# A change to a kernel

A Trainium2 kernel in raw Bass. Each change is traced through the code before it is run; then its result is given, and at the end why.

## The inputs

From the reference program:

~~~python
D_MODEL = 1024
BATCH = 1
SEQ = 512
DEPTH = 2
MIX_WIDTH = D_MODEL
A_HEADS = 4
A_HEAD_DIM = MIX_WIDTH // 2 // A_HEADS
A_WIDTH = A_HEADS * A_HEAD_DIM
B_HEADS = 4
B_HEAD_DIM = MIX_WIDTH // 2 // B_HEADS
B_WIDTH = B_HEADS * B_HEAD_DIM
IN_AB = A_WIDTH + 2 * B_WIDTH
CONV_WIDTH = 31
POOL_WINDOWS = (2, 4, 8, 16)
C_GROUPS = len(POOL_WINDOWS)
C_GROUP_DIM = D_MODEL // C_GROUPS
D_FF = int(math.ceil((8 * D_MODEL / 3) / 256) * 256)
N_EVEN = (DEPTH + 1) // 2
N_ODD = DEPTH // 2
RMS_EPS = 1e-6
LN_EPS = 1e-5
GRID_W = 64
CTX_LEN = 256
N_MIXERS = 2
BLOCK = 128
WINDOW = 128
HEAD_DIM = 64
A_HEADS_2 = D_MODEL // HEAD_DIM
A_KV_HEADS = max(1, A_HEADS_2 // 8)
B_HEADS_2 = D_MODEL // (2 * HEAD_DIM)
D_FF_2 = 4 * D_MODEL
N_MOD = 6
ROPE_BASE = 10000.0
SUBLN_EPS = 1e-5
NEG_INF = -1e30
DEEPNORM_ALPHA = (2 * DEPTH) ** 0.25
DEEPNORM_BETA = (8 * DEPTH) ** -0.25
N_A_LAYERS = (DEPTH + 1) // 2
N_B_LAYERS = DEPTH // 2
_drawn_inputs = setup_inputs
def setup_inputs(seed=0):
    out = dict(first_inputs(seed))
    for name, value in second_inputs(seed + 1).items():
        if name != "x":
            out[name + "_2"] = value
    return out
def setup_inputs(seed=0):
    import zlib
    import numpy as np
    out = dict(_drawn_inputs(seed))
    spreads = {}
    factors = {'conv_b': 3.7,
     'conv_ln_b': 7.282,
     'ctx_2': 3.409,
     'b_ada_2': 3.13,
     'a_wq_2': 5.403,
     'a_wk_2': 5.316,
     'a_sink_2': 8.0,
     'b_lq1_2': 64.0,
     'b_lk1_2': 64.0,
     'b_lq2_2': 8.0,
     'b_lk2_2': 64.0,
     'b_subln_g_2': 8.0}
    for name, (base, spread) in spreads.items():
        noise = np.random.default_rng([zlib.crc32(name.encode()), seed]).standard_normal(out[name].shape)
        drawn = base * np.exp(spread * noise) if base else spread * noise
        out[name] = __import__('jax').numpy.asarray(drawn.astype(out[name].dtype))
    for name, factor in factors.items():
        out[name] = (out[name] * factor).astype(out[name].dtype)
    return out
~~~

## The kernel

This version passes the check below. Parts that the changes do not touch are left out, as marked.

~~~python
import math
from contextlib import ExitStack
import numpy as np
import concourse.bass as bass
import concourse.mybir as mybir
F32 = mybir.dt.float32
F32R = mybir.dt.float32r
BF16 = mybir.dt.bfloat16
ALU = mybir.AluOpType
ACT = mybir.ActivationFunctionType
AX_X = mybir.AxisListType.X
P = 128
D = 1024
KT = D // P
T = 512
C = 256
TT = T + C
BLK = 2048
HALF = BLK // 2
RING = 3
QT = T // P
NTT = TT // P
DH = 64
# ... lines 24 to 27 left out
PADP = 8
HPAD = T + 2 * PADP
# ... lines 30 to 56 left out
B_WIN = 0
B_WOUT = B_WIN + 6
FF_BLOCKS = 5 * FF_IT + 2
B_FF = [B_WOUT + 4, B_WOUT + 4 + FF_BLOCKS + 1]
B_POOL = B_FF[0] + FF_BLOCKS
B_KV = B_FF[1] + FF_BLOCKS
B_WQA = B_KV + 2
B_WOA = B_WQA + 4
ML_BLOCKS = 2 * ML_IT
B_ML0 = B_WOA + 4
# ... lines 67 to 73 left out
for _name, _w in [
    ("mix_g", 2 * KT), ("ffn_g", 2 * KT), ("conv_w", 4 * TAPS), ("conv_b", 4), ("conv_ln_g", 4), ("conv_ln_b", 4),
# ... lines 76 to 82 left out
def build(nc, ins, out):
    ctx = ExitStack()
    with ctx:
# ... lines 86 to 94 left out
        norms = ["n1", "n2", "n3", "n4", "n5", "l1", "l2", "l3", "l4"]
        tiles = {n: KT for n in norms}
        share("sq", tiles)
# ... lines 98 to 100 left out
        share("y", {n: KT for n in norms if n not in ("n3", "n5")})
        for signal in ("hi", "out"):
            share(signal, {n: KT for n in norms if n not in ("n3", "l4")})
# ... lines 104 to 121 left out
        def sem(name):
            name = shared.get(name, (name, 0))[0]
            if name not in sems:
                sems[name] = ctx.enter_context(nc.semaphore(name))
            return sems[name]
        def when(name, count):
            return sem(name), count + shared.get(name, (name, 0))[1]
# ... lines 129 to 131 left out
        Ahi = sb("Ahi", [P, KT, TT], F32R)
        Ahi_at = nc.sbuf_base - 4 * KT * TT
        Alo = sb("Alo", [P, KT, TT], F32R)
        whi = sb("whi", [P, RING, BLK], F32R)
        raw = sb("raw", [P, RING, BLK])
        wlo = nc.alloc_sbuf_tensor_at("wlo", [P, RING, BLK], F32R, offset=nc.sbuf_base - 4 * RING * BLK)
        tmp = sb("tmp", [P, 4, TT])
# ... lines 139 to 183 left out
        hp, at = carve(0, KT, HPAD)
        pa, at = carve(at, 2, HPAD)
        pb, at = carve(at, 2, HPAD)
        assert at <= H_END
        icnt, at = carve(MODIN_END, 4, T)
# ... lines 189 to 196 left out
        vT = tmp[:, 1, :]
        kh, kl = std_r, rstd_r
        probA = [tmp[:, i, 0:641] for i in (2, 3, 0, 1)]
# ... lines 200 to 209 left out
        qs = [q01[:, 0, :], q01[:, 1, :], q23[:, 0, :], q23[:, 1, :], *(Ahi[:, 4 + h, :] for h in range(4))]
        rot = tmp[:, 0:2, :]
        swapB = tmp[:, 2:4, 0:T]
        probB = [tmp[:, 0, :], tmp[:, 2, :], std[:, :]]
        probB2 = [tmp[:, 1, :], tmp[:, 3, :]]
# ... lines 215 to 236 left out
        def mod(layer, which, k, src):
            return modT[:, layer, which * KT + k, src:src + 1]
        block = ctx.enter_context(nc.Block())
        @block.sync
        def _(sp):
            def load_small(name, dst):
                sp.dma_start(dst, ins[name]).then_inc(sem("small"), 16)
# ... lines 244 to 249 left out
            for b in range(RING):
                for half in range(2):
                    load(b, b, half)
            load_small("sel4", sel4[:, :])
            load_small("csd", csd)
            load_small("fmap", fmap)
            sp.dma_start(dft.rearrange("p a b c -> p (a b c)"), ins["dft"]).then_inc(sem("dft"), 16)
            sp.dma_start(ident[:, :], ins["ident"]).then_inc(sem("tables"), 16)
            sp.dma_start(X[:, :, T:TT], ins["ctxT"]).then_inc(sem("tables"), 16)
            with sp.Fori(1, N_BLOCKS // RING) as i:
                for s in range(RING):
                    for half in range(2):
                        sp.wait_ge(*when("w_used", 2 * RING * i + (2 * (s - RING) + half + 1)))
                        load(RING * i + s, s, half)
            for b in range(N_BLOCKS // RING * RING, N_BLOCKS):
                for half in range(2):
                    sp.wait_ge(*when("w_used", 2 * (b - RING) + half + 1))
                    load(b, b % RING, half)
            for h in range(2):
                sp.wait_ge(*when("l4_res", 4 * h + 4))
                sp.dma_start(out[:, 4 * h:4 * h + 4, :], X[:, 4 * h:4 * h + 4, 0:T]).then_inc(sem("stored"), 16)
            sp.wait_ge(*when("stored", 32))
        @block.gpsimd
        def _(pool):
            def split(s, half, loaded, nth):
                part = slice(half * HALF, (half + 1) * HALF)
                pool.wait_ge(*when(f"raw{s}{half}", loaded))
                pool.sem_inc(sem("w_turn"), 1)
                pool.tensor_scalar(whi[:, s, part], raw[:, s, part], 1.0, 1.0, ALU.mult, ALU.mult).then_inc(sem("w_hi"), 1)
                pool.wait_ge(*when("w_hi", nth))
                pool.tensor_tensor(wlo[:, s, part], raw[:, s, part], whi[:, s, part], ALU.subtract).then_inc(sem("w_split"), 1)
            def split_rings(first, end):
                with pool.Fori(first, end) as i:
# ... lines 283 to 289 stand in the diff
                    pool.wait_ge(*when("denA", N_UNITS * g + u + 1))
                    pool.sem_inc(sem("pool_turn"), 1)
                    prob = probA[u % 4][:, 0:len(keys(n)) * P]
                    pool.tensor_scalar(prob, prob, sm[:, u % 8, 2:3], 1.0, ALU.mult, ALU.mult).then_inc(sem("pA"), 1)
            split_rings(-(-B_WOA // RING), N_BLOCKS // RING)
            for b in range(N_BLOCKS // RING * RING, N_BLOCKS):
                for half in range(2):
                    split(b % RING, half, 16 * (b // RING) + 16, 2 * b + half + 1)
        @block.tensor
        def _(pe):
            def product(dst, cols, b, off, rhs, k, kn):
                mm = None
                for w, part in ((whi, 0), (whi, 1), (wlo, 0)):
                    for c, (c0, n) in enumerate(cols):
                        mm = pe.matmul(dst[c], w[:, b % RING, off:off + P], rhs(k, part, c0, n),
                                       start=(k == 0 and w is whi and part == 0), stop=(k == kn - 1 and w is wlo))
                return mm
            def a_rhs(k, part, c0, n):
                return (Ahi, Alo)[part][:, k, c0:c0 + n]
            def h_rhs(slot):
                return lambda k, part, c0, n: (hhi, hlo)[part][:, slot, k, c0:c0 + n]
            def columns(name, blocks, cols, dsts, ready=None):
                for k in range(KT):
                    if ready:
                        pe.wait_ge(*when(ready, k + 1))
                    for n, (b, at) in enumerate(blocks):
                        if k % 4 == 0:
                            pe.wait_ge(*when("w_split", 2 * b + (k // 4 + 1)))
                        for j in range(2):
                            mm = product(dsts[2 * n + j], cols, at, k * 256 + j * P, a_rhs, k, KT)
                            if j == 0 and k == KT - 1:
                                mm.then_inc(sem(name), 1)
# ... lines 322 to 325 left out
            def column_sums(name, bank, cols, src, src_ready):
                for k in range(KT):
                    pe.wait_ge(*when(src_ready, k + 1))
                    for c, (c0, n) in enumerate(cols):
                        mm = pe.matmul(ps[:, bank + c, 0:n], ones[:, :], src(k)[:, c0:c0 + n],
                                       start=(k == 0), stop=(k == KT - 1))
                    mm.then_inc(sem(name), 1)
            def squares(k):
                return tmp[:, k % 4, :]
# ... lines 335 to 346 left out
            def dense(name, b0, cols, ready, first_two=True):
                slots = 8 // len(cols)
                dst = [[ps[:, (j % slots) * len(cols) + c, 0:n] for c, (_, n) in enumerate(cols)] for j in range(8)]
                blocks = [(b0 + i, b0 + i) for i in range(4)]
                for i in ((0, 2, 3) if ready else range(4)):
# ... lines 352 to 354 left out
                    columns(f"{name}_done", blocks[i:i + 1 + both], cols, dst[2 * i:], ready if both else None)
# ... lines 356 to 358 left out
            win = [(B_WIN + i, B_WIN + i) for i in range(6)]
            banks = [[ps[:, j, :]] for j in range(8)]
            columns("win_done", win[0:2], X_ONLY, banks[0:4], "n1_out")
            columns("win_done", win[2:3], X_ONLY, banks[4:6])
            columns("win_done", win[3:4], X_ONLY, banks[6:8])
            pe.wait_ge(*when("u", 2))
            columns("win_done", win[4:5], X_ONLY, banks[0:2])
            columns("win_done", win[5:6], X_ONLY, banks[2:4])
# ... lines 367 to 395 left out
            for h in range(4):
# ... lines 397 to 399 left out
                pe.matmul(ps[:, h, :], ones[:, :], tmp[:, h, 0:T], start=True, stop=True).then_inc(sem("cvar"), 1)
            pe.wait_ge(*when("cstd", 4))
            dense("wout", B_WOUT, X_ONLY, "mix_out")
            def ada(b, slot, e):
                for k in range(KT):
                    if k % 4 == 0:
                        pe.wait_ge(*when("w_split", 2 * b + (k // 4 + 1)))
# ... lines 407 to 417 left out
            def down_job(name, i, b, at, m, rhs, cols, slots):
                if m % 4 == 0:
                    pe.wait_ge(*when("w_split", 2 * b + (m // 4 + 1)))
                pe.wait_ge(*when(f"{name}_dfree", 8 * i + (m + 9 - slots)))
                dst = [ps[:, 4 + len(cols) * (m % slots) + c, 0:n] for c, (_, n) in enumerate(cols)]
                for k in range(2):
                    mm = product(dst, cols, at, m // 4 * HALF + k * 512 + m % 4 * P, rhs, k, 2)
                mm.then_inc(sem("w_used" if m % 4 == 3 else f"{name}_down"), 1)
            def swiglu(f, name, ready):
                B0 = B_FF[f]
                def up(i, b, at):
                    for part in range(2):
                        ada(b + 2 * part, (at + 2 * part) % RING, part)
                        pe.wait_ge(*when(f"{name}_silu" if part == 0 else f"{name}_mul", 2 * i))
                        columns(f"{name}_up", [(b + 2 * part + 1, at + 2 * part + 1)], X_ONLY, banks[2 * part:2 * part + 2])
                    ada_select(name, i + 1)
                def down(i, b, at, slot):
                    pe.wait_ge(*when(f"{name}_h", 2 * i + 2))
                    for m in range(KT):
                        down_job(name, i, b, at, m, h_rhs(slot), X_ONLY, 2)
                for e in range(2):
                    ada(B0 + e, (B0 + e) % RING, e)
                columns(f"{name}_up", [(B0 + 2, B0 + 2), (B0 + 3, B0 + 3)], X_ONLY, banks[0:4], ready)
                ada_select(name, 1)
                def step(i, b, at, s):
                    pe.wait_ge(*when(f"{name}_ada", i + 1))
                    up(i + 1, b, at)
                    down(i, b + 4, at + 4, s)
                with pe.Fori(0, FF_IT // 3) as p:
                    for s in range(3):
                        at = B0 + 4 + 5 * s
                        step(3 * p + s, 15 * p + at, at, s)
                for i in range(FF_IT // 3 * 3, FF_IT - 1):
                    b = B0 + 4 + 5 * i
                    step(i, b, b, i % 3)
                i = FF_IT - 1
                b = B0 + 4 + 5 * i
                pe.wait_ge(*when(f"{name}_ada", i + 1))
                for e in range(2):
                    ada(b + e, (b + e) % RING, e)
                ada_select(name, i + 2)
                down(i, b + 2, b + 2, i % 3)
            rms("n2")
            pe.wait_ge(*when("c4", 3))
            swiglu(0, "ff0", "n2_out")
            rms("n3")
# ... lines 464 to 470 stand in the diff
                        pe.wait_ge(*when("pool_evac", j - 3))
                    for k in range(2):
                        mm = product([ps[:, 4 + j % 4, :]], X_ONLY, B_POOL, g // 2 * HALF + k * 512 + g % 2 * 256 + m * P,
                                     lambda k, part, c0, n: a_rhs(2 * g + k, part, c0, n), k, 2)
                    mm.then_inc(sem("w_used" if j % 4 == 3 else "pool_done"), 1)
            rms("n4")
            swiglu(1, "ff1", "n4_out")
            rms("n5")
            columns("kvA_done", [(B_KV, B_KV)], X_CTX, [[ps[:, 4, :], ps[:, 5, 0:C]], [ps[:, 6, :], ps[:, 7, 0:C]]], "n5_out")
            pe.wait_ge(*when("w_split", 2 * B_KV + 4))
            for k in range(KT):
                mm = product([ps[:, 0, :], ps[:, 1, 0:C]], X_CTX, B_KV + 1, k * 256, a_rhs, k, KT)
            mm.then_inc(sem("w_used"), 2)
            pe.wait_ge(*when("kvA_evac", 3))
            for t in range(NTT):
                mm = pe.transpose(psf[:, 4 * 512 + t * P:4 * 512 + (t + 1) * P], vT[:, t * P:(t + 1) * P], ident[:, :])
            mm.then_inc(sem("vA_done"), 1)
            pe.wait_ge(*when("vA", 1))
            dense("qA", B_WQA, X_CTX, None)
            def window_scores(u, g, e, h, n):
                q = qs[4 * e + h][:, n * P:(n + 1) * P]
                mid = 2 * (u % 2) * 512 + 512
                first, last = window(n)
                if last > first:
                    a = mid - (last - first) * P
                    ends = [k for k in (first, last - 1) if k != n]
                    for part in (kh, kl):
                        pe.matmul(psf[:, a:mid], q, part[:, first * P:last * P], start=(part is kh), stop=False,
                                  skip_group_check=True)
                    for k in ends:
                        at = a + (k - first) * P
# ... lines 502 to 550 left out
            dense("woA", B_WOA, X_CTX, "OA_split")
# ... lines 552 to 592 left out
            with pe.Fori(0, 4) as st:
                pe.wait_ge(*when("oB", 2 * st + 1))
                job = 0
                for which in range(2):
                    pe.wait_ge(*when("w_split", 6 * st + 2 * (B_QKV + which + 1)))
# ... lines 598 to 606 left out
                def values_of(t):
                    pe.wait_ge(*when("vB", 6 * st + t + 1))
                    for k in range(KT):
                        for a, w in ((Ahi, whi), (Alo, whi), (Ahi, wlo)):
                            mm = pe.matmul(ps[:, 6 + t % 2, 0:256], a[:, k, t * P:(t + 1) * P],
                                           w[:, (B_QKV + 2) % RING, k * 256:(k + 1) * 256],
                                           start=(k == 0 and a is Ahi and w is whi), stop=(k == KT - 1 and w is wlo))
                    done(mm, "vB_done", t == NTT - 1)
                pe.wait_ge(*when("w_split", 6 * st + 2 * (B_QKV + 3)))
# ... lines 616 to 640 left out
            for h in range(8):
                pe.wait_ge(*when("oB_sq", h + 1))
                for t in range(QT):
                    mm = pe.matmul(ps[:, 4, h * QT + t:h * QT + t + 1], tmp[:, h % 4, t * P:(t + 1) * P], ones[:, 0:1],
# ... lines 645 to 659 left out
        def _(act):
            def copy(dst, src, scale=1.0):
                return act.activation(dst, src, ACT.Copy, scale=scale)
            def norm_squares(name, src, ready, before, each, width):
                for k in range(KT):
# ... lines 665 to 670 left out
                    act.activation(tmp[:, k % 4, 0:width], src[:, k, 0:width], ACT.Square).then_inc(sem(f"{name}_sq"), 1)
# ... lines 672 to 676 left out
            def split_hi(name, src, ready, each, width):
                for k in range(KT):
                    act.wait_ge(*when(ready, each * (k + 1)))
                    copy(Ahi[:, k, 0:width], src(k)).then_inc(sem(f"{name}_hi"), 1)
            def normed(k):
                return tmp[:, k % 4, 0:T]
# ... lines 683 to 687 left out
            def split_hi_modulated(name, use, cols):
                for k in range(KT):
                    act.wait_ge(*when(f"{name}_m", len(cols) * (k + 1)))
                    for c, (c0, n) in enumerate(cols):
                        mm = act.activation(Ahi[:, k, c0:c0 + n], modin[:, k % 2, c0:c0 + n], ACT.Identity, bias=s2[:, use, k, c:c + 1])
                    mm.then_inc(sem(f"{name}_hi"), 1)
            def layernorm(name, cols, bank, use):
                width = sum(n for _, n in cols)
                norm_squares(name, X, f"{name}_d", 0, len(cols), width)
# ... lines 697 to 699 left out
                for k in range(KT):
                    act.wait_ge(*when(f"{name}_y", k + 1))
                    bias = v("ln2_b", KT + k) if use is None else rb[:, use, k:k + 1]
                    act.activation(X[:, k, 0:width], X[:, k, 0:width], ACT.Identity, bias=bias).then_inc(sem(f"{name}_res"), 1)
# ... lines 704 to 707 left out
            for t, j in enumerate((2, 3, 6, 7)):
# ... lines 709 to 712 left out
                act.activation(tmp[:, t, 0:T], ps[:, j, :], ACT.Sigmoid).then_inc(sem("sig"), 1)
# ... lines 714 to 729 left out
            def fourier_out(h):
                act.wait_ge(*when("y_done", h + 1))
                copy(Ahi[:, h, 0:T], ps[:, h, :]).then_inc(sem("mix_hi"), 1)
# ... lines 733 to 743 left out
            for h in range(4):
                act.wait_ge(*when("cd", h + 1))
                act.activation(tmp[:, h, 0:T], conv[:, h, :], ACT.Square).then_inc(sem("csq"), 1)
# ... lines 747 to 749 left out
            for h in range(4):
                act.wait_ge(*when("cy", h + 1))
                act.activation(tmp[:, h, 0:T], conv[:, h, :], ACT.Silu, bias=v("conv_ln_b", h)).then_inc(sem("csilu"), 1)
            for h in range(4):
                act.wait_ge(*when("csilu", h + 1))
                copy(Ahi[:, 4 + h, 0:T], tmp[:, h, 0:T]).then_inc(sem("mix_hi"), 1)
            def swiglu(f, name):
                B0 = B_FF[f]
                def rows(b_a, gap):
                    for e in range(2):
                        act.wait_ge(*block_used(b_a + gap * e))
                        copy(arow[:, e, :], ps[0:4, 6 + e, 0:256]).then_inc(sem(f"{name}_arow"), 1)
                def step(i, b, slot, first):
                    rows(b, 1 if first else 2)
                    for j in range(2):
                        if j:
                            act.wait_ge(*block_used(b + 2 if first else b + 1))
                        else:
                            act.wait_ge(*when(f"{name}_up", 2 * i + 1))
                        if not first:
                            act.wait_ge(*when(f"{name}_mul", 2 * i + j - 1))
                        act.activation(tmp[:, 2 + j, 0:T], ps[:, j, :], ACT.Silu).then_inc(sem(f"{name}_silu"), 1)
                    for j in range(2):
                        act.wait_ge(*when(f"{name}_mul", 2 * i + j + 1))
                        copy(hhi[:, slot, j, 0:T], tmp[:, j, 0:T]).then_inc(sem(f"{name}_hi"), 1)
                step(0, B0, 0, True)
                with act.Fori(0, FF_IT // 3) as p:
                    for s in range(3):
                        step(3 * p + s + 1, 15 * p + (B0 + 4 + 5 * s), (s + 1) % 3, False)
                for i in range(FF_IT // 3 * 3 + 1, FF_IT):
                    step(i, B0 + 5 * i - 1, i % 3, False)
                rows(B0 + 4 + 5 * (FF_IT - 1), 1)
            rms("n2", 0, "wout_evac", 0)
            act.dma_start(icnt.rearrange("p a b -> p (a b)"), ins["icnt"]).then_inc(sem("icnt"), 16)
            swiglu(0, "ff0")
            rms("n3", 0, "ff0_dfree", 8 * FF_IT, split=False)
# ... lines 786 to 791 stand in the diff
            swiglu(1, "ff1")
            rms("n5", 0, "ff1_dfree", 8 * FF_IT, split=False)
            split_hi_modulated("n5", 0, X_CTX)
            def swap_halves(swap, slot, src, scale):
                for q in range(4):
                    mm = copy(swap[32 * q:32 * q + 32, slot, :], src[32 * (q ^ 1):32 * (q ^ 1) + 32, :], scale)
                return mm
            act.wait_ge(*when("tables", 16 * 5))
            copy(maskb[:, 0, :], ident[:, :]).then_inc(sem("maskb"), 1)
            copy(maskb[:, 1:3, :], masks).then_inc(sem("maskb"), 1)
            for j in range(2):
                if j:
                    act.wait_ge(*block_used(B_KV))
                else:
                    act.wait_ge(*when("kvA_done", 1))
                bank = 4 + 2 * j
                copy(kd[:, j, T:TT], ps[:, bank + 1, 0:C])
                swap_halves(swapA, j, ps[:, bank, :], 1.0).then_inc(sem("kvA_swap"), 1)
            act.wait_ge(*block_used(B_KV + 1))
            copy(vT[:, 0:T], ps[:, 0, :])
            copy(vT[:, T:TT], ps[:, 1, 0:C]).then_inc(sem("kvA_evac"), 1)
            for j in range(8):
                if j % 2:
                    act.wait_ge(*block_used(B_WQA + j // 2))
                else:
                    act.wait_ge(*when("qA_done", j // 2 + 1))
                bank = 2 * (j % 4)
                copy(O[:, j, T:TT], ps[:, bank + 1, 0:C], SCALE)
                if j < 2:
                    act.wait_ge(*when("kvA_evac", 3))
                else:
                    act.wait_ge(*when("qA_evac", j - 1))
# ... lines 824 to 860 left out
            for k in range(KT):
                if k == 0:
                    act.wait_ge(*when("oA", 25))
                copy(Ahi[:, k, :], O[:, k, :]).then_inc(sem("OA_hi"), 1)
            layernorm("l1", X_CTX, 2, 1)
            def mlp(l, name, cols):
                B0 = B_ML[l]
                width = sum(n for _, n in cols)
                def step(i, b_u, slot, first):
                    for j in range(2):
# ... lines 871 to 876 left out
                        for c, (c0, n) in enumerate(cols):
                            mm = act.activation(tmp[:, 2 + j, c0:c0 + n], ps[:, j * len(cols) + c, 0:n], ACT.Relu)
                        mm.then_inc(sem(f"{name}_relu"), 1)
                    for j in range(2):
                        act.wait_ge(*when(f"{name}_mul", 2 * i + j + 1))
                        copy(hhi[:, slot, j, 0:width], tmp[:, j, 0:width]).then_inc(sem(f"{name}_hi"), 1)
# ... lines 883 to 891 left out
            with act.Fori(0, 4) as st:
                b = 3 * st + B_QKV
                def swapped(src, scale, nth):
                    act.wait_ge(*when("qkB", 4 * st + nth + 1))
                    swap_halves(swapB, nth % 2, src, scale).then_inc(sem("swB"), 1)
# ... lines 897 to 956 left out
            for h in range(8):
                act.wait_ge(*when("oB_t", 2 * h + 2))
                act.activation(tmp[:, h % 4, 0:T], tmp[:, h % 4, 0:T], ACT.Square).then_inc(sem("oB_sq"), 1)
            act.wait_ge(*when("oB_flag", 1))
            act.activation(hnorm[:, 1, :], ps[:, 4, 0:8 * QT], ACT.Sqrt, scale=1.0 / P, bias=epsr[:, 2:3]).then_inc(sem("oB_std"), 1)
            for h in range(8):
                act.wait_ge(*when("oB_n", h + 1))
                copy(Ahi[:, h, 0:T], O[:, h, 0:T]).then_inc(sem("OB_hi"), 1)
# ... lines 965 to 968 left out
        def _(dve):
            def split_lo(out_sem, hi_sem, k, src, width):
                dve.wait_ge(*when(hi_sem, k + 1))
                dve.tensor_tensor(Alo[:, k, 0:width], src, Ahi[:, k, 0:width], ALU.subtract).then_inc(sem(out_sem), 1)
            def norm_rstd(name, n_std, width):
                dve.wait_ge(*when(f"{name}_std", n_std))
                dve.reciprocal(rstd[:, 0:width], std[:, 0:width]).then_inc(sem(f"{name}_rstd"), 1)
                dve.wait_ge(*when(f"{name}_rstd", 1))
            def scaled(name, k, g, dst, width=T):
                return dve.scalar_tensor_tensor(out=dst, in0=X[:, k, 0:width], scalar=v(g[0], g[1] + k),
                                                in1=rstd[:, 0:width], op0=ALU.mult, op1=ALU.mult)
            def rms(name, g):
                norm_rstd(name, 1, T)
                for k in range(KT + 1):
                    if k < KT:
                        scaled(name, k, g, tmp[:, k % 4, 0:T]).then_inc(sem(f"{name}_y"), 1)
                    if k >= 1:
                        split_lo(f"{name}_out", f"{name}_hi", k - 1, tmp[:, (k - 1) % 4, 0:T], T)
            def modulated(name, k, use, c, c0, n):
                if k >= 2 and c == 0:
                    dve.wait_ge(*when(f"{name}_out", k - 1))
                dve.scalar_tensor_tensor(out=modin[:, k % 2, c0:c0 + n], in0=X[:, k, c0:c0 + n], scalar=s1[:, use, k, c:c + 1],
                                         in1=rstd[:, c0:c0 + n], op0=ALU.mult, op1=ALU.mult).then_inc(sem(f"{name}_m"), 1)
            def split_lo_modulated(name, k, use, cols):
                dve.wait_ge(*when(f"{name}_hi", k + 1))
                for c, (c0, n) in enumerate(cols):
                    mm = dve.scalar_tensor_tensor(out=Alo[:, k, c0:c0 + n], in0=modin[:, k % 2, c0:c0 + n],
                                                  scalar=s2[:, use, k, c:c + 1], in1=Ahi[:, k, c0:c0 + n],
                                                  op0=ALU.add, op1=ALU.subtract)
                mm.then_inc(sem(f"{name}_out"), 1)
            def layernorm(name, cols, bank, use):
                width = sum(n for _, n in cols)
                dve.wait_ge(*when(f"{name}_mu", 1))
                for k in range(KT):
                    for c, (c0, n) in enumerate(cols):
                        dve.scalar_tensor_tensor(out=X[:, k, c0:c0 + n], in0=ps[:, bank + c, 0:n], scalar=-1.0 / D,
                                                 in1=X[:, k, c0:c0 + n], op0=ALU.mult, op1=ALU.add).then_inc(sem(f"{name}_d"), 1)
                dve.wait_ge(*when(f"{name}_d", len(cols) * KT))
                norm_rstd(name, len(cols), width)
# ... lines 1008 to 1015 left out
                for k in range(KT):
                    gain = v("ln2_g", KT + k) if use is None else rg[:, use, k:k + 1]
                    dve.scalar_tensor_tensor(out=X[:, k, 0:width], in0=X[:, k, 0:width], scalar=gain, in1=rstd[:, 0:width],
                                             op0=ALU.mult, op1=ALU.mult).then_inc(sem(f"{name}_y"), 1)
# ... lines 1020 to 1027 left out
            dve.tensor_tensor(products, pairs[:, :, 0], pairs[:, :, 1], ALU.mult).then_inc(sem("lam"), 1)
            dve.wait_ge(*when("lam", 1))
            dve.tensor_reduce(lamt[:, 0:2], products, AX_X, ALU.add).then_inc(sem("lam"), 1)
            rms("n1", ("mix_g", 0))
            dve.wait_ge(*when("lam", 3))
            dve.tensor_tensor(lamt[:, 4:5], lamt[:, 2:3], lamt[:, 3:4], ALU.subtract).then_inc(sem("lam"), 1)
            dve.wait_ge(*when("lam", 4))
            dve.tensor_scalar(lamt[:, 5:6], lamt[:, 4:5], LAM_INIT, -1.0, ALU.add, ALU.mult).then_inc(sem("lam"), 1)
            dve.tensor_scalar(lamt[:, 6:7], v("subln_g", 0), 1.0 - LAM_INIT, SUB_SCALE, ALU.mult, ALU.mult).then_inc(sem("lam"), 1)
            dve.wait_ge(*when("upad", 1))
            w = _cols["conv_w"][0]
            for first in (0, 2):
                pair = (first, first + 1)
                for t in pair:
                    dve.wait_ge(*when("sig", t + 1))
                    dve.tensor_tensor(upad[:, t, PADC:PADC + T], ps[:, 2 * first + t % 2, :], tmp[:, t, 0:T],
                                      ALU.mult).then_inc(sem("u"), 1)
                dve.wait_ge(*when("u", first + 2))
                for t in pair:
                    dve.tensor_scalar(conv[:, t, :], upad[:, t, 0:T], vec[:, w + t * TAPS:w + t * TAPS + 1], v("conv_b", t),
                                      ALU.mult, ALU.add).then_inc(sem("tap"), 1)
                taps = first * (TAPS - 1)
                with dve.Fori(1, TAPS - 1) as tap:
                    for t in pair:
                        dve.wait_ge(*when("tap", 2 * tap + (taps + t - first - 1)))
                        dve.scalar_tensor_tensor(out=conv[:, t, :], in0=upad[:, t, bass.ds(tap, T)],
                                                 scalar=vec[:, bass.ds(tap + (w + t * TAPS), 1)], in1=conv[:, t, :],
                                                 op0=ALU.mult, op1=ALU.add).then_inc(sem("tap"), 1)
                for t in pair:
                    last = w + t * TAPS + TAPS - 1
                    dve.wait_ge(*when("tap", taps + 2 * (TAPS - 1) + t - first - 1))
                    dve.scalar_tensor_tensor(out=conv[:, t, :], in0=upad[:, t, TAPS - 1:TAPS - 1 + T], scalar=vec[:, last:last + 1],
                                             in1=conv[:, t, :], op0=ALU.mult, op1=ALU.add).then_inc(sem("conv"), 1)
# ... lines 1061 to 1063 left out
            dve.tensor_tensor(c4[:, :, 2:4], csil[:, :, :], c4[:, :, 0:2], ALU.subtract).then_inc(sem("c4"), 1)
            for h in range(4):
                dve.wait_ge(*when("cmu", h + 1))
                dve.scalar_tensor_tensor(out=conv[:, h, :], in0=ps[:, 4 + h, :], scalar=-1.0 / P, in1=conv[:, h, :],
                                         op0=ALU.mult, op1=ALU.add).then_inc(sem("cd"), 1)
            for h in range(4):
# ... lines 1070 to 1073 left out
                dve.scalar_tensor_tensor(out=conv[:, h, :], in0=conv[:, h, :], scalar=v("conv_ln_g", h), in1=pf[:, h, :],
                                         op0=ALU.mult, op1=ALU.mult).then_inc(sem("cy"), 1)
            for h in range(4):
                split_lo("mix_out", "mix_hi", 4 + h, tmp[:, h, 0:T], T)
            for j in range(8):
# ... lines 1079 to 1082 left out
                dve.tensor_tensor(X[:, j, 0:T], ps[:, j, :], X[:, j, 0:T], ALU.add).then_inc(sem("wout_evac"), 1)
            def swiglu(f, name):
                B0 = B_FF[f]
                dve.sem_inc(sem(f"{name}_dfree"), 8)
                def mods(pair):
                    dve.wait_ge(*when(f"{name}_sel", pair + 1))
                    a = _cols["b_ada"][0] + f * 2 * N_MOD * KT
                    dve.tensor_tensor(modT[:, f, bass.ds(4 * pair, 4), :].rearrange("p k s -> p (k s)"), ps[:, 6, 0:8],
                                      vec[:, bass.ds(8 * pair + a, 8)], ALU.add).then_inc(sem(f"{name}_ada"), 1)
                def hidden(i, b_u, j, first=False):
# ... lines 1093 to 1099 left out
                    dve.tensor_tensor(tmp[:, j, 0:T], ps[:, 2 + j, :], tmp[:, 2 + j, 0:T], ALU.mult).then_inc(sem(f"{name}_mul"), 1)
                def hidden_lo(i, slot, j):
                    dve.wait_ge(*when(f"{name}_hi", 2 * i + j + 1))
                    dve.tensor_tensor(hlo[:, slot, j, 0:T], tmp[:, j, 0:T], hhi[:, slot, j, 0:T],
                                      ALU.subtract).then_inc(sem(f"{name}_h"), 1)
                def add_down(i, b_d, m):
                    if m % 4 == 3:
                        dve.wait_ge(*when("w_used", 2 * b_d + (m // 4 + 1)))
                    else:
                        dve.wait_ge(*when(f"{name}_down", 6 * i + (m - m // 4 + 1)))
                    dve.wait_ge(*when(f"{name}_dfree", 8 * i + m + 1))
                    dve.tensor_tensor(X[:, m, 0:T], ps[:, 4 + m % 2, :], X[:, m, 0:T], ALU.add).then_inc(sem(f"{name}_dfree"), 1)
                def step(i, b, slot):
                    for j in range(2):
                        hidden(i + 1, b + 3, j)
                    mods(i + 1)
                    for m in range(KT):
                        add_down(i, b + 4, m)
                        if m < 2:
                            hidden_lo(i + 1, slot, m)
                for j in range(2):
                    hidden(0, B0 + 3, j, True)
                mods(0)
                for j in range(2):
                    hidden_lo(0, 0, j)
                with dve.Fori(0, FF_IT // 3) as p:
                    for s in range(3):
                        step(3 * p + s, 15 * p + (B0 + 4 + 5 * s), (s + 1) % 3)
                for i in range(FF_IT // 3 * 3, FF_IT - 1):
                    step(i, B0 + 4 + 5 * i, (i + 1) % 3)
                mods(FF_IT)
                for m in range(KT):
                    add_down(FF_IT - 1, B0 + FF_BLOCKS - 1, m)
            rms("n2", ("ffn_g", 0))
            swiglu(0, "ff0")
# ... lines 1135 to 1175 stand in the diff
                else:
                    dve.wait_ge(*when("pool_done", j - j // 4 + 1))
                dve.scalar_tensor_tensor(out=X[:, j, 0:T], in0=ps[:, 4 + j % 4, :], scalar=v("pool_scale", j), in1=X[:, j, 0:T],
                                         op0=ALU.mult, op1=ALU.add).then_inc(sem("pool_evac"), 1)
            rms("n4", ("ffn_g", KT))
            swiglu(1, "ff1")
            dve.wait_ge(*when("ff0_ada", ADA_PAIRS))
            dve.wait_ge(*when("ff1_ada", ADA_PAIRS))
            uses = [(0, 0, ("final_g", 0), None), (0, 3, ("ln1_g", 0), ("ln1_b", 0)), (1, 0, ("ln2_g", 0), ("ln2_b", 0)),
                    (1, 3, ("ln1_g", KT), ("ln1_b", KT))]
            for use, (layer, shift, gain, bias) in enumerate(uses):
                sc = modT[:, layer, (shift + 1) * KT:(shift + 2) * KT, :]
                dve.tensor_scalar(s1[:, use, :, :], sc, 1.0, None, ALU.add).then_inc(sem("mods"), 1)
                dve.tensor_scalar(rg[:, use, :], v(*gain, KT), ALPHA, None, ALU.mult).then_inc(sem("mods"), 1)
                if bias:
                    dve.tensor_scalar(rb[:, use, :], v(*bias, KT), ALPHA, None, ALU.mult).then_inc(sem("mods"), 1)
                else:
                    dve.tensor_copy(s2[:, use, :, :], modT[:, layer, shift * KT:(shift + 1) * KT, :]).then_inc(sem("mods"), 1)
            dve.wait_ge(*when("mods", 12))
            for use, (layer, shift, gain, bias) in enumerate(uses[1:], 1):
                for src in range(2):
                    dve.tensor_tensor(s2[:, use, :, src], s1[:, use, :, src], v(*bias, KT), ALU.mult).then_inc(sem("mods"), 1)
            dve.wait_ge(*when("mods", 18))
            for use, (layer, shift, gain, bias) in enumerate(uses):
                if bias:
                    dve.tensor_tensor(s2[:, use, :, :], s2[:, use, :, :], modT[:, layer, shift * KT:(shift + 1) * KT, :],
                                      ALU.add).then_inc(sem("mods"), 1)
                for src in range(2 if bias else 1):
                    dve.tensor_tensor(s1[:, use, :, src], s1[:, use, :, src], v(*gain, KT), ALU.mult).then_inc(sem("mods"), 1)
            dve.wait_ge(*when("mods", 28))
            dve.wait_ge(*when("tables", 16 * 5))
            norm_rstd("n5", 1, T)
            for k in range(KT + 1):
                if k < KT:
                    modulated("n5", k, 0, 0, 0, T)
                    dve.tensor_scalar(modin[:, k % 2, T:TT], X[:, k, T:TT], s1[:, 0, k, 1:2], None, ALU.mult).then_inc(sem("n5_m"), 1)
# ... lines 1212 to 1214 left out
            for k in range(KT):
                dve.tensor_scalar(X[:, k, T:TT], X[:, k, T:TT], ALPHA, None, ALU.mult)
                dve.scalar_tensor_tensor(out=X[:, k, 0:T], in0=X[:, k, 0:T], scalar=rg[:, 0, k:k + 1], in1=rstd[:, 0:T],
                                         op0=ALU.mult, op1=ALU.mult).then_inc(sem("n5_res"), 1)
            def rotate(dst, src, scale, half, plain_sem, rot_sem, out_sem):
                dve.scalar_tensor_tensor(out=dst, in0=src, scalar=scale, in1=cosq, op0=ALU.mult,
                                         op1=ALU.mult).then_inc(sem(plain_sem[0]), 1)
                dve.tensor_tensor(half, half, sinq, ALU.mult).then_inc(sem(rot_sem[0]), 1)
                dve.wait_ge(*when(plain_sem[0], plain_sem[1]))
                dve.wait_ge(*when(rot_sem[0], rot_sem[1]))
                dve.tensor_tensor(dst, dst, half, ALU.add).then_inc(sem(out_sem), 1)
            def move(dst, src):
                return dve.tensor_scalar(dst, src, 1.0, None, ALU.mult)
# ... lines 1228 to 1239 left out
            with dve.Fori(0, 2) as g:
                def take_query(e, h):
                    half = slice(DH * (h % 2), DH * (h % 2) + DH)
                    other = slice(DH - DH * (h % 2), 2 * DH - DH * (h % 2))
                    dve.wait_ge(*when("qs_hi", 8 * g + (4 * e + h + 1)))
                    dve.tensor_tensor(qs[4 * e + h][other], O[half, bass.ds(4 * g + (2 * e + h // 2), 1), :].rearrange("p a t -> p (a t)"),
                                       qs[4 * e + h][half], ALU.subtract).then_inc(sem("qs"), 1)
                dve.wait_ge(*when("ks_hi", g + 1))
                dve.tensor_tensor(kl[:, :], kd[:, bass.ds(g, 1), :].rearrange("p a t -> p (a t)"), kh[:, :],
                                  ALU.subtract).then_inc(sem("ks"), 1)
# ... lines 1250 to 1281 left out
            for j in range(8):
                if j % 2:
                    dve.wait_ge(*block_used(B_WOA + j // 2))
                else:
                    dve.wait_ge(*when("woA_done", j // 2 + 1))
                for c, (c0, n) in enumerate(X_CTX):
                    mm = dve.scalar_tensor_tensor(out=X[:, j, c0:c0 + n], in0=ps[:, 2 * (j % 4) + c, 0:n],
                                                  scalar=mod(0, 2, j, c), in1=X[:, j, c0:c0 + n], op0=ALU.mult, op1=ALU.add)
                mm.then_inc(sem("woA_evac"), 1)
            layernorm("l1", X_CTX, 0, 1)
            def mlp(l, name, cols):
                B0 = B_ML[l]
                width = sum(n for _, n in cols)
                dve.sem_inc(sem(f"{name}_dfree"), 8)
                def hidden(i, j, first=False):
# ... lines 1297 to 1299 left out
                    r = tmp[:, 2 + j, 0:width]
                    dve.tensor_tensor(tmp[:, j, 0:width], r, r, ALU.mult).then_inc(sem(f"{name}_mul"), 1)
                def hidden_lo(i, slot, j):
                    dve.wait_ge(*when(f"{name}_hi", 2 * i + j + 1))
                    dve.tensor_tensor(hlo[:, slot, j, 0:width], tmp[:, j, 0:width], hhi[:, slot, j, 0:width],
                                      ALU.subtract).then_inc(sem(f"{name}_h"), 1)
                def add_down(i, b_d, m):
# ... lines 1307 to 1311 left out
                    for c, (c0, n) in enumerate(cols):
                        mm = dve.scalar_tensor_tensor(out=X[:, m, c0:c0 + n], in0=ps[:, 4 + len(cols) * (m % (4 // len(cols))) + c, 0:n],
                                                      scalar=mod(l, 5, m, c), in1=X[:, m, c0:c0 + n],
                                                      op0=ALU.mult, op1=ALU.add)
# ... lines 1316 to 1338 left out
            with dve.Fori(0, 4) as st:
# ... lines 1340 to 1345 left out
                def query_lo(m):
                    dve.wait_ge(*when("qkB_hi", 4 * st + m + 1))
                    for t in range(2):
                        rows = slice(DH * t, DH * t + DH)
                        q_two = rot[rows, m, 0:T].rearrange("p (a n) -> p a n", a=2)
                        for half in range(2):
                            mm = dve.tensor_tensor(qB[m][DH * half:DH * half + DH, 4 + 2 * t:6 + 2 * t, :], q_two,
                                                   qB[m][rows, 2 * t:2 * t + 2, :], ALU.subtract)
                    mm.then_inc(sem("qkB_lo"), 1)
                def key_lo(m):
                    dve.wait_ge(*when("qkB_hi", 4 * st + 3 + m))
                    for t in range(2):
                        rows, other = slice(DH * t, DH * t + DH), slice(DH - DH * t, 2 * DH - DH * t)
                        mm = dve.tensor_tensor(kB[m][t][other], rot[rows, m, :], kB[m][t][rows], ALU.subtract)
# ... lines 1360 to 1368 left out
                def divisors(u):
# ... lines 1370 to 1374 left out
                    dve.tensor_tensor(c[:, 6:7], c[:, 5:6], lamt[:, 5:6], ALU.mult).then_inc(sem("denB"), 1)
                def finish(u):
# ... lines 1377 to 1380 left out
                    dve.scalar_tensor_tensor(out=p0, in0=p1, scalar=sm[:, u % 4, 6:7], in1=p0, op0=ALU.mult,
                                             op1=ALU.add).then_inc(sem("pB"), 1)
# ... lines 1383 to 1401 left out
            for h in range(8):
                if h >= 4:
                    dve.wait_ge(*when("oB_ms", h - 3))
                dve.tensor_scalar(tmp[:, h % 4, 0:T], O[:, h, 0:T], SUB_SCALE, SUB_CLAMP, ALU.mult, ALU.min).then_inc(sem("oB_t"), 1)
                dve.wait_ge(*when("oB_t", 2 * h + 1))
                dve.tensor_scalar(tmp[:, h % 4, 0:T], tmp[:, h % 4, 0:T], -SUB_CLAMP, None, ALU.max).then_inc(sem("oB_t"), 1)
# ... lines 1408 to 1413 left out
            dve.tensor_tensor(hnorm[:, 1, :], hnorm[:, 1, :], hnorm[:, 0, :], ALU.mult).then_inc(sem("oB_r"), 1)
            for i in range(9):
                if i < 8:
                    dve.wait_ge(*when("oB_b", i + 1))
                    dve.scalar_tensor_tensor(out=O[:, i, 0:T], in0=O[:, i, 0:T], scalar=lamt[:, 6:7], in1=ps[:, 4 + i % 4, :],
                                             op0=ALU.mult, op1=ALU.mult).then_inc(sem("oB_n"), 1)
# ... lines 1420 to 1422 left out
            for j in range(8):
# ... lines 1424 to 1427 left out
                dve.scalar_tensor_tensor(out=X[:, j, 0:T], in0=ps[:, j, :], scalar=mod(1, 2, j, 0), in1=X[:, j, 0:T],
                                         op0=ALU.mult, op1=ALU.add).then_inc(sem("woB_evac"), 1)
# ... lines 1430 to 1432 left out
def constants():
# ... lines 1434 to 1444 left out
    out["icnt"] = np.broadcast_to((1.0 / np.array(cnt)).astype(f).reshape(1, -1), (P, 4 * T))
# ... lines 1446 to 1459 left out
def stream(a):
    blocks = []
    win = by_inputs(a["w_in_ab"][0])
    blocks += [win[2], win[4], win[3], win[5], win[0], win[1]]
# ... lines 1464 to 1492 left out
def vectors(a):
    every = lambda x: np.broadcast_to(np.asarray(x).reshape(1, -1), (P, np.asarray(x).size))
    parts = {
        "mix_g": features(a["norm_mix_g"]), "ffn_g": features(a["norm_ffn_g"]),
# ... lines 1497 to 1522 left out
~~~

## The check

Each version is built for the chip and then run in the instruction-level simulator with its race detector on. The run must end, and the outputs must be finite and agree with the reference within bounds. A version can fail by a data race, a semaphore race, a deadlock, NaN or inf, wrong values, a read of memory that it has not written, or a refusal by the build. The simulator fills memory that was never written with NaN and refuses most reads of bytes that still belong to an earlier tile.

## Change 1, to the kernel above

~~~diff
--- before.py
+++ after.py
@@ -283,7 +283,12 @@
                     for s in range(RING):
                         for half in range(2):
                             split(s, half, 16 * i + 16, 2 * RING * i + (2 * s + half + 1))
-            split_rings(0, -(-B_WOA // RING))
+            split_rings(0, -(-B_POOL // RING))
+            pool.wait_ge(*when("w_split", 2 * RING * -(-B_POOL // RING)))
+            for k in range(6):
+                pool.wait_ge(*when("pool_hi", k + 1))
+                pool.tensor_tensor(Alo[:, k, 0:T], tmp[:, k % 4, 0:T], Ahi[:, k, 0:T], ALU.subtract).then_inc(sem("pool_lo"), 1)
+            split_rings(-(-B_POOL // RING), -(-B_WOA // RING))
             with pool.Fori(0, 2) as g:
                 for u in range(N_UNITS):
                     e, n, h = UNITS[u]
@@ -464,7 +469,7 @@
             for g in range(4):
                 if g % 2 == 0:
                     pe.wait_ge(*when("w_split", 2 * B_POOL + g // 2 + 1))
-                pe.wait_ge(*when("pool_in", g + 1))
+                pe.wait_ge(*(when("pool_lo", 2 * g + 2) if g < 3 else when("pool_last", 2)))
                 for m in range(2):
                     j = 2 * g + m
                     if j >= 4:
@@ -786,6 +791,7 @@
             for k in range(KT):
                 act.wait_ge(*when("pool_y", k // 2 + 1))
                 copy(Ahi[:, k, 0:T], tmp[:, k % 4, 0:T]).then_inc(sem("pool_hi"), 1)
+            act.wait_ge(*when("pool_lo", 6))
             rms("n4", 0, "pool_evac", 0)
             for name, dst in (("cosq", cosq), ("sinq", sinq), ("masks", masks.rearrange("p a k -> p (a k)"))):
                 act.dma_start(dst, ins[name]).then_inc(sem("tables"), 16)
@@ -1135,41 +1141,38 @@
             for a in (0, PADP + T):
                 dve.memset(hp[:, :, a:a + PADP], 0.0).then_inc(sem("hp"), 1)
             norm_rstd("n3", 1, T)
-            for k in range(KT):
-                scaled("n3", k, ("mix_g", KT), hp[:, k, PADP:PADP + T]).then_inc(sem("hp"), 1)
             dve.wait_ge(*when("icnt", 16))
             n_win = 0
-            for g in range(5):
-                if g < 4:
-                    dve.wait_ge(*when("hp", 2 + 2 * g + 2))
-                    if g:
-                        dve.wait_ge(*when("pool_y", g))
-                    src, width = hp[:, 2 * g:2 * g + 2, :], HPAD
-                    for d in range(g + 1):
-                        dst = (pa, pb)[d % 2]
-                        width -= 1 << d
-                        if d:
-                            dve.wait_ge(*when("win", n_win))
-                        dve.tensor_tensor(dst[:, :, 0:width], src[:, :, 0:width], src[:, :, 1 << d:(1 << d) + width],
-                                          ALU.add).then_inc(sem("win"), 1)
-                        n_win += 1
-                        src = dst
-                    start = PADP - (1 << g)
-                    other = (pb, pa)[g % 2]
-                    dve.wait_ge(*when("win", n_win))
-                    for m in range(2):
-                        dve.tensor_tensor(other[:, m, 0:T], src[:, m, start:start + T], icnt[:, g, :], ALU.mult).then_inc(sem("win"), 1)
-                    n_win += 2
-                    dve.wait_ge(*when("win", n_win))
-                    if g >= 2:
-                        dve.wait_ge(*when("pool_in", g - 1))
-                    dve.tensor_tensor(tmp[:, 2 * (g % 2):2 * (g % 2) + 2, 0:T], other[:, :, 0:T],
-                                      hp[:, 2 * g:2 * g + 2, PADP:PADP + T], ALU.subtract).then_inc(sem("pool_y"), 1)
-                if g >= 1:
-                    for k in (2 * g - 2, 2 * g - 1):
-                        dve.wait_ge(*when("pool_hi", k + 1))
-                        ins_ = dve.tensor_tensor(Alo[:, k, 0:T], tmp[:, k % 4, 0:T], Ahi[:, k, 0:T], ALU.subtract)
-                    ins_.then_inc(sem("pool_in"), 1)
+            for g in range(4):
+                for k in (2 * g, 2 * g + 1):
+                    scaled("n3", k, ("mix_g", KT), hp[:, k, PADP:PADP + T]).then_inc(sem("hp"), 1)
+                dve.wait_ge(*when("hp", 2 + 2 * g + 2))
+                if g:
+                    dve.wait_ge(*when("pool_y", g))
+                src, width = hp[:, 2 * g:2 * g + 2, :], HPAD
+                for d in range(g + 1):
+                    dst = (pa, pb)[d % 2]
+                    width -= 1 << d
+                    if d:
+                        dve.wait_ge(*when("win", n_win))
+                    dve.tensor_tensor(dst[:, :, 0:width], src[:, :, 0:width], src[:, :, 1 << d:(1 << d) + width],
+                                      ALU.add).then_inc(sem("win"), 1)
+                    n_win += 1
+                    src = dst
+                start = PADP - (1 << g)
+                other = (pb, pa)[g % 2]
+                dve.wait_ge(*when("win", n_win))
+                for m in range(2):
+                    dve.tensor_tensor(other[:, m, 0:T], src[:, m, start:start + T], icnt[:, g, :], ALU.mult).then_inc(sem("win"), 1)
+                n_win += 2
+                dve.wait_ge(*when("win", n_win))
+                if g >= 2:
+                    dve.wait_ge(*when("pool_lo", 2 * g - 2))
+                dve.tensor_tensor(tmp[:, 2 * (g % 2):2 * (g % 2) + 2, 0:T], other[:, :, 0:T],
+                                  hp[:, 2 * g:2 * g + 2, PADP:PADP + T], ALU.subtract).then_inc(sem("pool_y"), 1)
+            for k in (6, 7):
+                dve.wait_ge(*when("pool_hi", k + 1))
+                dve.tensor_tensor(Alo[:, k, 0:T], tmp[:, k % 4, 0:T], Ahi[:, k, 0:T], ALU.subtract).then_inc(sem("pool_last"), 1)
             for j in range(8):
                 if j % 4 == 3:
                     dve.wait_ge(*when("w_used", 2 * B_POOL + j // 4 + 1))
~~~

### Trace

1. The diff, hunk by hunk.
 - Pool: one `split_rings` loop becomes two, divided at `-(-B_POOL // RING)`. Between them stand a wait on `w_split` and six subtractions reading `tmp`, `Ahi` and writing `Alo`, with `pool_lo`.
 - PE: `pool_in` is replaced by `pool_lo` for g<3 and `pool_last` for g=3.
 - ACT: `pool_lo` 6 is awaited before `rms("n4", ...)`.
 - DVE: the `hp` scaling moves inside the group loop, the low parts of k=0..5 leave, k=6,7 follow the loop with `pool_last`, and the reuse wait on `tmp` becomes `pool_lo`.

2. Block numbers. `D_FF` is 2816. With `FF_IT` on an omitted line, 256 columns per iteration gives 11, so `FF_BLOCKS` = 57, `B_FF[0]` = 10 and `B_POOL` = 67. The first loop covers i=0..22, blocks 0..68. Each block gives two `w_split` increments, 138 in all. The added wait asks for 2*3*23 = 138, exactly what the loop supplies. The second loop starts at i=23 with nth = 138+1, so the counts continue unbroken.

3. Can Pool reach the subtractions? Its last split needs raw slot 2 of block 68. SP issues that load after `w_used` 2*(68-3)+2 = 132, which means block 65 is used. Block 65 belongs to the last `ada` pair of ff0 (64, 65), and block 66 is its last down block. PE uses both before n3 ends, and neither needs anything from the pool stage. Block 67, which PE reads in this stage with `w_split` 135 and 136, is also split before Pool pauses. Block 69 is first wanted in ff1, after the pause. The division leaves no needed block stranded.

4. Does the new handshake close a cycle?
 - g=0: DVE issues `pool_y` 1, ACT gives `pool_hi` 1, 2, Pool gives `pool_lo` 1, 2.
 - g=1: DVE waits only for `hp` 6, `pool_y` 1 and `win`. ACT gives `pool_hi` 3, 4, then Pool gives `pool_lo` 3, 4.
 - g=2: DVE waits for `pool_lo` 2*2-2 = 2, available from g=0.
 - g=3: DVE waits for 4, available from g=1.
 - The tail waits for `pool_hi` 7 and 8, which need `pool_y` 4, already issued.
 Every wait points backwards. ACT's wait for `pool_lo` 6 comes after its eight copies, and Pool's sixth needs only `pool_hi` 6. No cycle.

5. Is `tmp` overwritten under Pool? Group 2 writes slots 0 and 1. Their readers are ACT copies k=0,1 and Pool subtractions k=0,1. `pool_lo` 2 covers Pool, and each Pool subtraction awaited the matching `pool_hi`, so the ACT copies are covered too. Group 3 rewrites slots 2 and 3 after `pool_lo` 4, covering k=2,3. Slots 0 and 1 then hold k=4,5 until n4's squares rewrite them, which ACT holds back by `act.wait_ge(*when("pool_lo", 6))`.

6. Slots 2 and 3 at n4 are read by DVE for k=6,7. The n4 squares are passed "pool_evac" as their readiness name; the wait itself is on an omitted line. Increments of `pool_evac` come from DVE instructions behind both `pool_last` instructions. The Trainium skill's VectorE page says an instruction starts only after the preceding one has drained its pipeline, and its PSUM page that the queue is strict FIFO. An evacuation that has completed therefore follows the end of both reads.

7. `Alo` and `Ahi` for PE. g=0,1,2 wait for `pool_lo` 2, 4, 6: k=0..1, 2..3, 4..5. Each Pool increment rides on the subtraction itself, and the Trainium skill's GPSIMD page says completion waits for all eight cores' writes to land. g=3 waits for `pool_last` 2, covering k=6,7. `Ahi` follows through `pool_hi`, awaited by Pool or DVE. Does Pool write `Alo` before ff0's matmuls have read it? `pool_hi` 1 follows `pool_y` 1, which DVE issues behind the last ff0 evacuations, and those awaited the last down block's `w_used`. PE had issued its up products earlier and completes matmuls in order. Ordered.

8. After the stage, n4 rewrites `Ahi` on ACT, which has awaited `pool_lo` 6, so Pool's reads are over. `Alo` is rewritten by DVE after the n4 statistics, which need `X` evacuated from the matmuls that read `Alo`. Ordered as well.

9. Do Pool's neighbouring instructions conflict? The split before writes `wlo`, and its completion is awaited. The six subtractions write distinct `Alo` columns and read none of each other's outputs, so the skill's warning about one core reading another core's fresh Pool output has no case here. The split after touches `raw` and `whi` only.

10. Operand legality. The Pool operation subtracts F32R `Ahi` from an F32 `tmp` slice into F32R `Alo`, all in SBUF with 128 partitions and 512 columns. GPSIMD's PSUM ban is not touched. `wlo` is formed from the same kinds of operands. The values equal those DVE produced before.

11. DVE's `hp` counts. Two memsets give 2, then two scalings per group. At g=0 the wait is 4 and 4 have been issued; at g=1 it is 6 with 6 issued; at g=3 it is 10 with 10 issued. The wait never exceeds the supply. The scalings of k=6,7 read `X` and `rstd` later than before, but DVE's wait for `hp` 10 covers them, and `X` is first rewritten by `pool_evac` after that wait, and `rstd` by n4 after that.

12. The `pa`/`pb` chain. For g≥1 the first add writes `pa` after `pool_y` g, the last reader of the previous group. Window waits use the running `n_win`, which adds g+1 and then 2 per group as printed. Nothing there changed but indentation.

13. Semaphores. `pool_in` goes, with both its waits and its increment replaced in the diff; `pool_lo` and `pool_last` arrive, one more name net. `pool_lo` is incremented only by Pool and `pool_last` only by DVE, so each count has one in-order source. The total and the omitted `share` lines cannot be checked: a chain naming `pool_in`, or a full set of semaphores, would matter. No printed line shows either.

14. Weighing. No printed line yields a certain or possible failure. The riskiest access is Pool's read of `tmp` slots 0 and 1 for k=4,5 against n4's squares, closed by ACT's wait for `pool_lo` 6; reuse within the stage is closed by `pool_lo` 2g-2. What remains is the unseen semaphore sharing and budget. The forecast is a pass.

Verdict before the run: it passes the check (chance of passing: 87 in 100).

### Result

The version passed the check.

## Why change 1 passed

A near version failed with a data race:

~~~text
RaceCondition: Single-core race (core 0)
WRITE(tmp) without proper synchronization with prior op READ(tmp) which is Pool instruction #308, but this WRITE is only synchronized with Pool instructions through #307.
Prior Instruction I-220 :  PL TensorTensor wait:S[pool_hi]>=5 out=[dt.float32r@Alo_set+3072:[[6144, 128], [1, 512]]] in=[dt.float32@tmp_set:[[3072, 128], [1, 512]], dt.float32r@Ahi_set+3072:[[6144, 128], [1, 512]]] op=AluOpType.subtract  update:S[pool_lo]++1
Current Instruction I-8704 : ACT Activation wait:S[pool_evac]>=1 out=[dt.float32@tmp_set:[[3072, 128], [1, 512]]] in=[dt.float32@X_set:[[6144, 128], [1, 512]], 0, 1, 0] func=ActivationFunctionType.Square  update:S[sq]++1
~~~

From that version to this one:

~~~diff
--- before.py
+++ after.py
@@ -792,4 +792,5 @@
                 act.wait_ge(*when("pool_y", k // 2 + 1))
                 copy(Ahi[:, k, 0:T], tmp[:, k % 4, 0:T]).then_inc(sem("pool_hi"), 1)
+            act.wait_ge(*when("pool_lo", 6))
             rms("n4", 0, "pool_evac", 0)
             for name, dst in (("cosq", cosq), ("sinq", sinq), ("masks", masks.rearrange("p a k -> p (a k)"))):
~~~

The easiest break is tmp slot reuse after the pool stage. Pool's subtractions for k=4 and k=5 read `tmp[:, k % 4, 0:T]`, slots 0 and 1, and n4's first squares on ACT rewrite those slots.

Inside the stage, DVE's `dve.wait_ge(*when("pool_lo", 2 * g - 2))` reaches only 4 at g=3, so it covers k=0..3. `pool_evac` 1 carries that knowledge on to ACT, but nothing about k=4. PE's wait for `pool_lo` 6 guards g=2's product, which `pool_evac` 1 does not need.

The near version lacked only `act.wait_ge(*when("pool_lo", 6))`. Its message names that pair: I-220 waits `S[pool_hi]>=5` and writes `Alo_set+3072`, which is k=4 (4*768), reading tmp slot 0. I-8704 is the n4 square waiting `S[pool_evac]>=1` and writing the same slot. ACT was synchronized with Pool through #307, likely the k=3 subtraction, while the read is #308.

With the line present, ACT awaits all six Pool completions before n4. The deciding rule, from the message, is that a write must be synchronized with the completion of every prior read on another engine. The code supplies it through increments attached to the subtractions.

The trace in hindsight. The forecast was right. Step 5 decided it, naming the slots and the wait that the near version lacked.

Step 6 is false in "an instruction starts only after the preceding one has drained its pipeline": the VectorE page holds only some instructions and says one that is not held starts earlier. Slots 2 and 3 rest on DVE's in-order queue, which the detector accepted; the chip was not run.

Step 9 is false in "The split after touches `raw` and `whi` only": `split` also writes `wlo`. Its conclusion stands, since no split touches `tmp`, `Ahi` or `Alo`.

Steps 2 and 3 rest on `FF_IT`, defined on an omitted line. The pass settles step 13's doubts about semaphore sharing and budget for this build.

To carry over. When part of a loop's reads moves to another engine, list the last reads of each rotating slot and check that the next phase's writer waits for their completion, since the reuse waits inside the loop stop short of the final trips.
